# A change to a kernel

A Trainium2 kernel in Tile. Each change is traced through the code before it is run; then its result is given, and at the end why.

## The inputs

From the reference program:

~~~python
D_MODEL = 1024
BATCH = 1
SEQ = 512
DEPTH = 1
DEC_BATCH = 1
DEC_SEQ = 256
PAST_LEN = 128
HEAD_DIM = 64
N_HEADS_A = 8
N_HEADS_B = 4
N_HEADS_TOTAL = N_HEADS_A + N_HEADS_B
DILATED_BRANCHES = ((128, 1), (512, 4), (2048, 16))
A_WIDTH = N_HEADS_A * HEAD_DIM
B_QK_WIDTH = N_HEADS_B * 2 * HEAD_DIM
B_V_WIDTH = N_HEADS_B * 2 * HEAD_DIM
IN_WIDTH = 3 * A_WIDTH + 2 * B_QK_WIDTH + B_V_WIDTH
MIX_WIDTH = A_WIDTH + B_V_WIDTH
NUM_BUCKETS = 32
MAX_DISTANCE = 1024
Q_BLOCK = 128
N_KEYS = 128
N_EXPERTS = N_KEYS * N_KEYS
PEER_HEADS = 8
D_KEY = 256
D_KEY_HALF = D_KEY // 2
PEER_TOPK = 16
TOKEN_CHUNK = 128
NORM_EPS = 1e-6
NEG_INF = -1e30
ATTN_SCALE = HEAD_DIM ** -0.5
kernel_name = 'hymba_dilated_diff_peer_encoder'
_drawn_inputs = setup_inputs
def setup_inputs(seed: int = 0) -> dict:
    key = jax.random.key(seed)
    ks = jax.random.split(key, 20)
    f32 = jnp.float32
    def gain(k, shape):
        return 1.0 + 0.01 * jax.random.normal(k, shape, f32)
    return {
        'x_prompt': jax.random.normal(ks[0], (BATCH, SEQ, D_MODEL), f32),
        'x_sample': jax.random.normal(ks[1], (DEC_BATCH, DEC_SEQ, D_MODEL), f32),
        'rel_bias': 0.1 * jax.random.normal(ks[2], (NUM_BUCKETS, N_HEADS_TOTAL), f32),
        'attn_norm_g': gain(ks[3], (DEPTH, D_MODEL)),
        'w_in': jax.random.normal(ks[4], (DEPTH, D_MODEL, IN_WIDTH), f32) * D_MODEL ** -0.5,
        'q_norm_a': gain(ks[5], (DEPTH, HEAD_DIM)),
        'k_norm_a': gain(ks[6], (DEPTH, HEAD_DIM)),
        'q_norm_b': gain(ks[7], (DEPTH, HEAD_DIM)),
        'k_norm_b': gain(ks[8], (DEPTH, HEAD_DIM)),
        'lambda_q1': 0.1 * jax.random.normal(ks[9], (DEPTH, HEAD_DIM), f32),
        'lambda_k1': 0.1 * jax.random.normal(ks[10], (DEPTH, HEAD_DIM), f32),
        'lambda_q2': 0.1 * jax.random.normal(ks[11], (DEPTH, HEAD_DIM), f32),
        'lambda_k2': 0.1 * jax.random.normal(ks[12], (DEPTH, HEAD_DIM), f32),
        'diff_norm_g': gain(ks[13], (DEPTH, 2 * HEAD_DIM)),
        'w_out': jax.random.normal(ks[14], (DEPTH, MIX_WIDTH, D_MODEL), f32) * MIX_WIDTH ** -0.5,
        'ffn_norm_g': gain(ks[15], (DEPTH, D_MODEL)),
        'peer_w_q': jax.random.normal(ks[16], (DEPTH, D_MODEL, PEER_HEADS * D_KEY), f32) * D_MODEL ** -0.5,
        'peer_sub_keys': jax.random.normal(ks[17], (DEPTH, 2, N_KEYS, D_KEY_HALF), f32) * D_KEY_HALF ** -0.5,
        'peer_u': jax.random.normal(ks[18], (DEPTH, N_EXPERTS, D_MODEL), f32) * D_MODEL ** -0.5,
        'peer_v': jax.random.normal(ks[19], (DEPTH, N_EXPERTS, D_MODEL), f32) * D_MODEL ** -0.5,
    }
def setup_inputs(seed=0):
    import zlib
    import numpy as np
    out = dict(_drawn_inputs(seed))
    spreads = {}
    factors = {'attn_norm_g': 6.214,
     'q_norm_a': 8.0,
     'k_norm_a': 8.0,
     'q_norm_b': 8.0,
     'k_norm_b': 8.0,
     'lambda_q1': 7.3,
     'lambda_k1': 8.0,
     'diff_norm_g': 8.0,
     'ffn_norm_g': 8.0,
     'peer_w_q': 4.334,
     'peer_sub_keys': 4.288,
     'peer_u': 4.779,
     'peer_v': 4.278,
     'lambda_q2': 8.0,
     'lambda_k2': 8.0}
    for name, (base, spread) in spreads.items():
        noise = np.random.default_rng([zlib.crc32(name.encode()), seed]).standard_normal(out[name].shape)
        drawn = base * np.exp(spread * noise) if base else spread * noise
        out[name] = __import__('jax').numpy.asarray(drawn.astype(out[name].dtype))
    for name, factor in factors.items():
        out[name] = (out[name] * factor).astype(out[name].dtype)
    return out
~~~

## The kernel

This version passes the check below.

~~~python
import math
from contextlib import ExitStack
import numpy as np
import concourse.bass as bass
import concourse.tile as tile
from concourse import mybir
from concourse._compat import with_exitstack
F32 = mybir.dt.float32
F32R = mybir.dt.float32r
U32 = mybir.dt.uint32
AF = mybir.ActivationFunctionType
OP = mybir.AluOpType
AX = mybir.AxisListType
PSUM = bass.MemoryType.PSUM
DRAM = bass.MemoryType.DRAM
P = 128
D = 1024
DC = D // P
HD = 64
NHA = 8
NHB = 4
NH = NHA + NHB
TOPK = 16
PH = 8
NK = 128
NPK = PH * TOPK
EPS = 1e-6
SPAN = 512
NREL = 2 * SPAN
LAM0 = 0.8 - 0.6 * math.exp(-0.3 * 0)
SEQS = ((0, 4), (4, 2))
NT = 6
DENSE = 4
@with_exitstack
def tile_kernel(ctx, tc, xs_in, relb, onehot, logm, g1, w_in, gqk, lamv, gdiff, w_out, g2, g2row,
                w_q, skT, uT, uv, out_p, out_s, dbg=None):
    nc = tc.nc
    V, S, G, T = nc.vector, nc.scalar, nc.gpsimd, nc.tensor
    def f(ap):
        return ap.bitcast(F32)
    const = ctx.enter_context(tc.tile_pool(name="const", bufs=1))
    dram = ctx.enter_context(tc.tile_pool(name="dram", bufs=1, space=DRAM))
    def mm3(ps, ah, al, bh, bl, start, stop):
        T.matmul(ps, ah, bh, start=start, stop=False)
        T.matmul(ps, ah, bl, start=False, stop=False)
        T.matmul(ps, al, bh, start=False, stop=stop)
    ident = const.tile([P, P], F32, name="ident")
    G.memset(ident, 0.0)
    G.affine_select(out=ident, in_=ident, compare_op=OP.not_equal, fill=1.0, base=0,
                    pattern=[[-1, P]], channel_multiplier=1)
    iota_r = const.tile([P, P], F32, name="iota_r")
    G.iota(iota_r, pattern=[[1, P]], base=0, channel_multiplier=0, allow_small_or_imprecise_dtypes=True)
    mhalf = const.tile([P, 32], F32, name="mhalf")
    V.memset(mhalf, -0.5)
    g1c = const.tile([P, DC], F32, name="g1c")
    nc.sync.dma_start(g1c, g1)
    g2c = const.tile([P, DC], F32, name="g2c")
    nc.sync.dma_start(g2c, g2)
    gqk_c = const.tile([P, 4], F32, name="gqk_c")
    nc.sync.dma_start(gqk_c, gqk)
    gd_c = const.tile([P, 1], F32, name="gd_c")
    nc.sync.dma_start(gd_c, gdiff)
    V.tensor_scalar(gd_c, gd_c, 1.0 - LAM0, None, op0=OP.mult)
    gq_c = const.tile([P, 2], F32, name="gq_c")
    for m in range(2):
        V.tensor_scalar(gq_c[:, m:m + 1], gqk_c[:, 2 * m:2 * m + 1], HD ** -0.5, None, op0=OP.mult)
    lamc = const.tile([P, 1], F32, name="lamc")
    bias_d = dram.tile([NH, P, NREL], F32, name="bias_d")
    x1_d = [dram.tile([P, D], F32, name=f"x1_d{t}") for t in range(NT)]
    with tc.tile_pool(name="setup", bufs=1) as sp, tc.tile_pool(name="setup_ps", bufs=2, space=PSUM) as pp:
        lv = sp.tile([P, 4, HD], F32, name="lv")
        nc.sync.dma_start(lv, bass.AP(tensor=lamv.tensor, offset=lamv.offset, ap=[[0, P], [HD, 4], [1, HD]]))
        lsum = sp.tile([P, 2], F32, name="lsum")
        lscr = sp.tile([P, 2, HD], F32, name="lscr")
        V.tensor_tensor(lscr[:, 0], lv[:, 0], lv[:, 1], op=OP.mult)
        V.tensor_tensor(lscr[:, 1], lv[:, 2], lv[:, 3], op=OP.mult)
        V.tensor_reduce(lsum, lscr, axis=AX.X, op=OP.add)
        S.activation(lsum, lsum, AF.Exp)
        V.tensor_tensor(lamc, lsum[:, 0:1], lsum[:, 1:2], op=OP.subtract)
        V.tensor_scalar(lamc, lamc, LAM0, None, op0=OP.add)
        rb = sp.tile([32, NH], F32, name="rb")
        nc.sync.dma_start(rb, relb)
        oh = sp.tile([32, NREL], F32, name="oh")
        nc.sync.dma_start(oh, onehot)
        lm = sp.tile([NH, NREL], F32, name="lm")
        nc.sync.dma_start(lm, logm)
        bsum = sp.tile([NH, NREL], F32, name="bsum")
        for m in range(2):
            pb = pp.tile([P, 512], F32, name="pb")
            T.matmul(pb[:NH], rb, oh[:, m * 512:(m + 1) * 512], start=True, stop=True)
            V.tensor_tensor(bsum[:, m * 512:(m + 1) * 512], pb[:NH], lm[:, m * 512:(m + 1) * 512], op=OP.add)
        nc.sync.dma_start(bias_d, bsum[:, None, :].to_broadcast([NH, P, NREL]))
    front = ctx.enter_context(ExitStack())
    ps_mm = front.enter_context(tc.tile_pool(name="ps_mm", bufs=2, space=PSUM))
    ps_o = front.enter_context(tc.tile_pool(name="ps_o", bufs=2, space=PSUM))
    ps_tr = front.enter_context(tc.tile_pool(name="ps_tr", bufs=2, space=PSUM))
    ps_pl = front.enter_context(tc.tile_pool(name="ps_pl", bufs=2, space=PSUM))
    def split(hi, lo, raw, low=None):
        S.copy(hi, raw)
        (low or G).tensor_tensor(lo, raw, f(hi), op=OP.subtract)
    def norm_transpose(xt, gcol, dst_hi, dst_lo, c0, pool, xs_out=None):
        ss = pool.tile([P, 1], F32, name="ss")
        scr = pool.tile([P, D], F32, name="nscr")
        S.activation(scr, xt, AF.Square, accum_out=ss)
        ms = pool.tile([P, 1], F32, name="ms")
        V.tensor_scalar(ms, ss, 1.0 / D, EPS, op0=OP.mult, op1=OP.add)
        rs = pool.tile([P, 1], F32, name="rs")
        G.tensor_tensor(rs, ms, mhalf[:, :1], op=OP.pow)
        xs = xs_out if xs_out is not None else scr
        V.tensor_scalar(xs, xt, rs, None, op0=OP.mult)
        for h in range(2):
            pt = ps_tr.tile([P, 512], F32, name="pt")
            for k in range(4):
                T.transpose(pt[:, k * P:(k + 1) * P], xs[:, (4 * h + k) * P:(4 * h + k + 1) * P], ident)
            for k in range(4):
                d = 4 * h + k
                S.activation(dst_hi[:, d, c0:c0 + P], pt[:, k * P:(k + 1) * P], AF.Copy, scale=gcol[:, d:d + 1])
                V.scalar_tensor_tensor(dst_lo[:, d, c0:c0 + P], pt[:, k * P:(k + 1) * P], gcol[:, d:d + 1],
                                       f(dst_hi[:, d, c0:c0 + P]), op0=OP.mult, op1=OP.subtract)
    seq_of = [(0, t) for t in range(4)] + [(1, t) for t in range(2)]
    at = front.enter_context(ExitStack())
    projp = at.enter_context(tc.tile_pool(name="projp", bufs=1))
    proj = projp.tile([P, NT, 6, 512], F32, name="proj")
    hrs = projp.tile([P, NT, 4, 8], F32, name="hrs")
    xtp = front.enter_context(ExitStack())
    xtpool = xtp.enter_context(tc.tile_pool(name="xtp", bufs=1))
    xT = [[xtpool.tile([P, DC, n * P], F32R, name=f"xT{m}{i}") for i in range(2)]
          for m, (_, n) in enumerate(SEQS)]
    with tc.tile_pool(name="inp", bufs=2) as ip, tc.tile_pool(name="wst", bufs=1) as wp:
        for t in range(NT):
            xt = ip.tile([P, D], F32, name="xt")
            nc.sync.dma_start(xt, xs_in[t * P:(t + 1) * P, :])
            m, tt = seq_of[t]
            norm_transpose(xt, g1c, xT[m][0], xT[m][1], tt * P, ip)
        for nb in range(6):
            wh, wl = [], []
            for hf in range(2):
                raw = wp.tile([P, 4, 512], F32, name="wraw", bufs=2)
                nc.sync.dma_start(raw, w_in[hf * 512:(hf + 1) * 512, nb * 512:(nb + 1) * 512]
                                  .rearrange("(k p) n -> p k n", p=P))
                h_ = wp.tile([P, 4, 512], F32R, name="wh", bufs=3)
                l_ = wp.tile([P, 4, 512], F32R, name="wl", bufs=3)
                for k in range(4):
                    split(h_[:, k], l_[:, k], raw[:, k])
                wh.append(h_)
                wl.append(l_)
            for t in range(NT):
                m, tt = seq_of[t]
                cs = slice(tt * P, (tt + 1) * P)
                ps = ps_mm.tile([P, 512], F32, name="pmm")
                for d in range(DC):
                    mm3(ps, xT[m][0][:, d, cs], xT[m][1][:, d, cs], wh[d // 4][:, d % 4], wl[d // 4][:, d % 4],
                        d == 0, d == DC - 1)
                S.copy(proj[:, t, nb], ps)
                if nb in (2, 5):
                    continue
                qb = nb if nb < 2 else nb - 1
                sq = ip.tile([P, 8, HD], F32, name="sq")
                S.activation(sq.rearrange("p h d -> p (h d)"), ps, AF.Square)
                hs = ip.tile([P, 8], F32, name="hs")
                V.tensor_reduce(hs, sq, axis=AX.X, op=OP.add)
                V.tensor_scalar(hs, hs, 1.0 / HD, EPS, op0=OP.mult, op1=OP.add)
                G.tensor_tensor(hrs[:, t, qb], hs, mhalf[:, :8], op=OP.pow)
    xtp.close()
    mixs = ctx.enter_context(ExitStack())
    mixp = mixs.enter_context(tc.tile_pool(name="mixp", bufs=1, side="right"))
    mixT = [mixp.tile([P, DC, n * P], F32, name=f"mixT{m}") for m, (_, n) in enumerate(SEQS)]
    with tc.tile_pool(name="att", bufs=2) as ap_, tc.tile_pool(name="att1", bufs=1) as ap1:
        def qk_planes(t0, n, blk, col, gq, gk):
            qh = ap_.tile([P, 512], F32R, name="qh", bufs=4)
            kh = ap_.tile([P, 512], F32R, name="kh", bufs=4)
            kl = ap_.tile([P, 512], F32R, name="kl", bufs=4)
            w = n * P
            pq = ps_pl.tile([P, 512], F32, name="pl")
            pk = ps_pl.tile([P, 512], F32, name="pl")
            for pd, b, e in ((pq, blk, V), (pk, blk + 1, G)):
                qb = b if b < 2 else b - 1
                dup = ap_.tile([P, 4, 2, HD], F32, name=f"dup{b % 3}")
                e.tensor_tensor(dup[:, :n], proj[:, t0:t0 + n, b, None, col:col + HD].to_broadcast([P, n, 2, HD]),
                                hrs[:, t0:t0 + n, qb, col // HD, None, None].to_broadcast([P, n, 2, HD]), op=OP.mult)
                for i in range(n):
                    T.transpose(pd[:, i * P:(i + 1) * P], dup[:, i].rearrange("p a d -> p (a d)"), ident)
            S.activation(kh[:, :w], pk[:, :w], AF.Copy, scale=gk)
            V.scalar_tensor_tensor(kl[:, :w], pk[:, :w], gk, f(kh[:, :w]), op0=OP.mult, op1=OP.subtract)
            S.activation(qh[:, :w], pq[:, :w], AF.Copy, scale=gq)
            V.scalar_tensor_tensor(qh[HD:, :w], pq[HD:, :w], gq[HD:], f(qh[HD:, :w]), op0=OP.mult, op1=OP.subtract)
            return qh, kh, kl
        def probs(planes, q, n, toe):
            qh, kh, kl = planes
            w = n * P
            ps = ps_mm.tile([P, 512], F32, name="pmm")
            T.matmul(ps[:, :w], qh[:, q * P:(q + 1) * P], kh[:, :w], start=True, stop=False)
            T.matmul(ps[:, :w], qh[:, q * P:(q + 1) * P], kl[:, :w], start=False, stop=True)
            sc = ap_.tile([P, 512], F32, name="sc", bufs=4)
            mx = ap_.tile([P, 1], F32, name="mx", bufs=8)
            V.tensor_tensor_reduce(sc[:, :w], ps[:, :w], toe[:, 384 - P * q:384 - P * q + w], -1.0, 3.0e38,
                                   OP.add, OP.min, mx)
            pr = ap_.tile([P, 512], F32, name="pr", bufs=4)
            sm = ap_.tile([P, 1], F32, name="sm", bufs=8)
            S.activation(pr[:, :w], sc[:, :w], AF.Exp, bias=mx, scale=-1.0, accum_out=sm)
            rc = ap_.tile([P, 1], F32, name="rc", bufs=8)
            V.reciprocal(rc, sm)
            return pr, rc
        def transpose_probs(pr, q, n):
            pth = ap_.tile([P, 4, P], F32R, name="pth", bufs=4)
            ptl = ap_.tile([P, 4, P], F32R, name="ptl", bufs=4)
            pt = ps_tr.tile([P, 512], F32, name="pt")
            for k in range(n):
                T.transpose(pt[:, k * P:(k + 1) * P], pr[:, k * P:(k + 1) * P], ident)
            ptv = pt[:, :n * P].rearrange("p (k q) -> p k q", q=P)
            S.copy(pth[:, :n], ptv)
            V.tensor_tensor(ptl[:, :n], ptv, f(pth[:, :n]), op=OP.subtract)
            return pth, ptl
        def toeplitz(h):
            toe = ap_.tile([P, 896], F32, name="toe")
            nc.sync.dma_start(toe, bass.AP(tensor=bias_d.tensor, offset=bias_d.offset + h * P * NREL + 127,
                                           ap=[[NREL - 1, P], [1, 896]]))
            return toe
        for m, (t0, n) in enumerate(SEQS):
            w = n * P
            vh = ap1.tile([P, 4, 512], F32R, tag="vh", name="vah")
            vl = ap1.tile([P, 4, 512], F32R, tag="vl", name="val")
            for i in range(n):
                split(vh[:, i], vl[:, i], proj[:, t0 + i, 2])
            for pair in range(4):
                for hh in range(2):
                    h = 2 * pair + hh
                    po = ps_o.tile([P, 512], F32, name="pmm")
                    toe = toeplitz(h)
                    planes = qk_planes(t0, n, 0, h * HD, gq_c[:, 0:1], gqk_c[:, 1:2])
                    for q in range(n):
                        pr, rc = probs(planes, q, n, toe)
                        pn = ap_.tile([P, 512], F32, name="pn", bufs=4)
                        G.tensor_scalar(pn[:, :w], pr[:, :w], rc, 1.0, op0=OP.mult, op1=OP.mult)
                        pth, ptl = transpose_probs(pn, q, n)
                        vc = slice(pair * P, (pair + 1) * P)
                        for k in range(n):
                            mm3(po[:, q * P:(q + 1) * P], vh[:, k, vc], vl[:, k, vc], pth[:, k], ptl[:, k],
                                k == 0, k == n - 1)
                    hs = slice(hh * HD, (hh + 1) * HD)
                    S.copy(mixT[m][hs, pair, :w], po[hs, :w])
            bh = ap1.tile([P, 4, 512], F32R, tag="vh", name="vbh")
            bl = ap1.tile([P, 4, 512], F32R, tag="vl", name="vbl")
            for i in range(n):
                split(bh[:, i], bl[:, i], proj[:, t0 + i, 5])
            for h in range(NHB):
                toe = toeplitz(NHA + h)
                pl1 = qk_planes(t0, n, 3, (2 * h) * HD, gq_c[:, 1:2], gqk_c[:, 3:4])
                pl2 = qk_planes(t0, n, 3, (2 * h + 1) * HD, gq_c[:, 1:2], gqk_c[:, 3:4])
                po = ps_o.tile([P, 512], F32, name="pmm")
                for q in range(n):
                    p1, r1 = probs(pl1, q, n, toe)
                    p2, r2 = probs(pl2, q, n, toe)
                    pn = ap_.tile([P, 512], F32, name="pn", bufs=4)
                    G.tensor_scalar(pn[:, :w], p2[:, :w], r2, lamc, op0=OP.mult, op1=OP.mult)
                    V.scalar_tensor_tensor(pn[:, :w], p1[:, :w], r1, pn[:, :w], op0=OP.mult, op1=OP.subtract)
                    pth, ptl = transpose_probs(pn, q, n)
                    qs = slice(q * P, (q + 1) * P)
                    for k in range(n):
                        mm3(po[:, qs], pth[:, k], ptl[:, k], bh[:, k, h * P:(h + 1) * P],
                            bl[:, k, h * P:(h + 1) * P], k == 0, k == n - 1)
                pov = po[:, :w].rearrange("p (q d) -> p q d", d=P)
                sq = ap_.tile([P, 4, P], F32, name="osq")
                S.activation(sq[:, :n].rearrange("p q d -> p (q d)"), po[:, :w], AF.Square)
                hs = ap_.tile([P, 4], F32, name="ohs")
                V.tensor_reduce(hs[:, :n], sq[:, :n], axis=AX.X, op=OP.add)
                V.tensor_scalar(hs[:, :n], hs[:, :n], 1.0 / P, EPS, op0=OP.mult, op1=OP.add)
                hr = ap_.tile([P, 4], F32, name="ohr")
                G.tensor_tensor(hr[:, :n], hs[:, :n], mhalf[:, :n], op=OP.pow)
                on = ap_.tile([P, 4, P], F32, name="on")
                V.tensor_tensor(on[:, :n], pov, hr[:, :n, None].to_broadcast([P, n, P]), op=OP.mult)
                pt = ps_tr.tile([P, 512], F32, name="pt")
                for q in range(n):
                    T.transpose(pt[:, q * P:(q + 1) * P], on[:, q], ident)
                S.activation(mixT[m][:, 4 + h, :w], pt[:, :w], AF.Copy, scale=gd_c)
    at.close()
    late = ctx.enter_context(tc.tile_pool(name="late", bufs=1, side="left"))
    x2T = [[late.tile([P, DC, n * P], F32R, name=f"x2T{m}{i}") for i in range(2)] for m, (_, n) in enumerate(SEQS)]
    x2 = [late.tile([P, D], F32, name=f"x2_{t}") for t in range(NT)]
    if dbg is not None and "mix" in dbg:
        for m, (t0, n) in enumerate(SEQS):
            nc.sync.dma_start(dbg["mix"][:, :, t0 * P:(t0 + n) * P], mixT[m])
    with tc.tile_pool(name="outp", bufs=2) as op_, tc.tile_pool(name="wo", bufs=1) as wp:
        g2b = op_.tile([P, D], F32, name="g2b", bufs=1)
        nc.sync.dma_start(g2b, bass.AP(tensor=g2row.tensor, offset=g2row.offset, ap=[[0, P], [1, D]]))
        oh_ = wp.tile([P, DC, D], F32R, name="woh")
        ol_ = wp.tile([P, DC, D], F32R, name="wol")
        for d in range(DC):
            raw = op_.tile([P, D], F32, name="woraw")
            nc.sync.dma_start(raw, w_out[d * P:(d + 1) * P, :])
            split(oh_[:, d], ol_[:, d], raw)
        for t in range(NT):
            m, tt = seq_of[t]
            cs = slice(tt * P, (tt + 1) * P)
            xt = op_.tile([P, D], F32, name="xt2", bufs=1)
            nc.sync.dma_start(xt, xs_in[t * P:(t + 1) * P, :])
            x1 = op_.tile([P, D], F32, name="x1")
            mh = op_.tile([P, DC, P], F32R, name="mh", bufs=1)
            ml = op_.tile([P, DC, P], F32R, name="ml", bufs=1)
            split(mh, ml, mixT[m][:, :, cs])
            for h in range(2):
                hs = slice(h * 512, (h + 1) * 512)
                ps = ps_mm.tile([P, 512], F32, name="pmm")
                for d in range(DC):
                    mm3(ps, mh[:, d], ml[:, d], oh_[:, d, hs], ol_[:, d, hs],
                        d == 0, d == DC - 1)
                V.tensor_tensor(x1[:, hs], ps, xt[:, hs], op=OP.add)
            nc.sync.dma_start(x1_d[t], x1)
            norm_transpose(x1, g2c, x2T[m][0], x2T[m][1], tt * P, op_, xs_out=x2[t])
            G.tensor_tensor(x2[t], x2[t], g2b, op=OP.mult)
    if dbg is not None and "x1" in dbg:
        for t in range(NT):
            nc.sync.dma_start(dbg["x1"][t * P:(t + 1) * P], x1_d[t])
    mixs.close()
    eidx = [late.tile([P, NPK], U32, name=f"eidx{t}") for t in range(NT)]
    gate = [late.tile([P, NPK], F32, name=f"gate{t}") for t in range(NT)]
    with tc.tile_pool(name="rt1", bufs=1) as rp1:
      with tc.tile_pool(name="rt", bufs=2) as rp:
        sk = [rp1.tile([P, 2, P], F32R, name=f"sk{i}") for i in range(2)]
        skr = rp1.tile([P, 2, P], F32, name="skr")
        nc.sync.dma_start(skr, skT.rearrange("z k n -> k z n"))
        split(sk[0], sk[1], skr)
        tv = [rp1.tile([P, PH, 2, TOPK], F32, name=f"tv{t}") for t in range(NT)]
        ti = [rp1.tile([P, PH, 2, TOPK], U32, name=f"ti{t}") for t in range(NT)]
        for wb in range(8):
            raw = rp.tile([P, DC, 256], F32, name="wqraw")
            nc.sync.dma_start(raw, w_q[:, wb * 256:(wb + 1) * 256].rearrange("(k p) n -> p k n", p=P))
            qh_ = rp.tile([P, DC, 256], F32R, name="wqh")
            ql_ = rp.tile([P, DC, 256], F32R, name="wql")
            for d in range(0, DC, 2):
                split(qh_[:, d:d + 2], ql_[:, d:d + 2], raw[:, d:d + 2])
            for pz in (2 * wb, 2 * wb + 1):
                p_, z = divmod(pz, 2)
                ws = slice(z * P, (z + 1) * P)
                qT = {}
                for m, (t0, n) in enumerate(SEQS):
                    w = n * P
                    ps = ps_mm.tile([P, 512], F32, name="pmm")
                    for d in range(DC):
                        mm3(ps[:, :w], qh_[:, d, ws], ql_[:, d, ws], x2T[m][0][:, d], x2T[m][1][:, d],
                            d == 0, d == DC - 1)
                    hh = rp.tile([P, 512], F32R, name=f"qTh{m}")
                    ll = rp.tile([P, 512], F32R, name=f"qTl{m}")
                    S.copy(hh[:, :w], ps[:, :w])
                    V.tensor_tensor(ll[:, :w], ps[:, :w], f(hh[:, :w]), op=OP.subtract)
                    pt = ps_tr.tile([P, 512], F32, name="pt")
                    for i in range(n):
                        cs = slice(i * P, (i + 1) * P)
                        mm3(pt[:, cs], hh[:, cs], ll[:, cs], sk[0][:, z], sk[1][:, z], True, True)
                    sc = rp.tile([P, 4, NK], F32, name=f"sc{m}", bufs=4)
                    S.copy(sc[:, :n].rearrange("p t k -> p (t k)"), pt[:, :w])
                    for i in range(n):
                        t = t0 + i
                        a, b = tv[t][:, p_, z, 0:8], tv[t][:, p_, z, 8:16]
                        s2 = rp.tile([P, NK], F32, name="s2", bufs=3)
                        V.max(a, sc[:, i])
                        V.max_index(ti[t][:, p_, z, 0:8], a, sc[:, i])
                        V.match_replace(s2, a, sc[:, i], -3.0e38)
                        V.max(b, s2)
                        V.max_index(ti[t][:, p_, z, 8:16], b, s2)
      with tc.tile_pool(name="rt2", bufs=2) as rp:
        for t in range(NT):
            cand = rp.tile([P, PH, TOPK, TOPK], F32, name="cand")
            G.tensor_tensor(cand, tv[t][:, :, 0, :, None].to_broadcast([P, PH, TOPK, TOPK]),
                            tv[t][:, :, 1, None, :].to_broadcast([P, PH, TOPK, TOPK]), op=OP.add)
            best = rp.tile([P, PH, TOPK], F32, name="best")
            pos = rp.tile([P, PH, TOPK], U32, name="pos")
            for p_ in range(PH):
                cf = cand[:, p_].rearrange("p a b -> p (a b)")
                a, b = best[:, p_, 0:8], best[:, p_, 8:16]
                V.max(a, cf)
                V.max_index(pos[:, p_, 0:8], a, cf)
                c2 = rp.tile([P, 256], F32, name="c2", bufs=3)
                V.match_replace(c2, a, cf, -3.0e38)
                V.max(b, c2)
                V.max_index(pos[:, p_, 8:16], b, c2)
            g_ = gate[t].rearrange("p (a b) -> p a b", b=TOPK)
            V.tensor_tensor(g_, best, best[:, :, 0:1].to_broadcast([P, PH, TOPK]), op=OP.subtract)
            S.activation(gate[t], gate[t], AF.Exp)
            gs = rp.tile([P, PH], F32, name="gs")
            V.tensor_reduce(gs, g_, axis=AX.X, op=OP.add)
            gr = rp.tile([P, PH], F32, name="gr")
            V.reciprocal(gr, gs)
            V.tensor_tensor(g_, g_, gr[:, :, None].to_broadcast([P, PH, TOPK]), op=OP.mult)
            tif = rp.tile([P, PH, 2, TOPK], F32, name="tif")
            V.tensor_copy(tif, ti[t])
            kk = rp.tile([P, 2, PH, TOPK], U32, name="kk")
            V.tensor_scalar(kk[:, 0], pos, 4, None, op0=OP.logical_shift_right)
            V.tensor_scalar(kk[:, 1], pos, 15, None, op0=OP.bitwise_and)
            kf = rp.tile([P, 2, PH, TOPK], F32, name="kf")
            V.tensor_copy(kf, kk)
            ij = rp.tile([P, 2, PH, TOPK], F32, name="ij")
            for z in range(2):
                eq = rp.tile([P, PH, TOPK, TOPK], F32, name="eq")
                V.tensor_tensor(eq, kf[:, z, :, :, None].to_broadcast([P, PH, TOPK, TOPK]),
                                iota_r[:, None, None, :TOPK].to_broadcast([P, PH, TOPK, TOPK]), op=OP.is_equal)
                G.tensor_tensor(eq, eq, tif[:, :, z, None, :].to_broadcast([P, PH, TOPK, TOPK]), op=OP.mult)
                V.tensor_reduce(ij[:, z], eq, axis=AX.X, op=OP.add)
            ef = rp.tile([P, NPK], F32, name="ef")
            V.scalar_tensor_tensor(ef, ij[:, 0].rearrange("p a b -> p (a b)"), float(NK),
                                   ij[:, 1].rearrange("p a b -> p (a b)"), op0=OP.mult, op1=OP.add)
            V.tensor_copy(eidx[t], ef)
    if dbg is not None and "eidx" in dbg:
        for t in range(NT):
            nc.sync.dma_start(dbg["eidx"][t * P:(t + 1) * P], eidx[t])
            nc.sync.dma_start(dbg["gate"][t * P:(t + 1) * P], gate[t])
    front.close()
    with tc.tile_pool(name="ga", bufs=2) as gp:
        for t in range(NT):
            acc = gp.tile([P, D], F32, name="acc")
            nc.sync.dma_start(acc, x1_d[t])
            for b in range(0, NPK, 4):
                rows = []
                h = gp.tile([P, 4], F32, name="h", bufs=4)
                wgt = gp.tile([P, 4], F32, name="wgt", bufs=4)
                for k in range(4):
                    r = gp.tile([P, 2 * D], F32, name="row", bufs=9)
                    G.indirect_dma_start(out=r, out_offset=None, in_=uv,
                                         in_offset=bass.IndirectOffsetOnAxis(ap=eidx[t][:, b + k:b + k + 1], axis=0))
                    scr = gp.tile([P, D], F32, name="gscr")
                    V.tensor_tensor_reduce(scr, r[:, :D], x2[t], 1.0, 0.0, OP.mult, OP.add, h[:, k:k + 1])
                    rows.append(r)
                S.activation(wgt, h, AF.Gelu)
                V.tensor_tensor(wgt, wgt, gate[t][:, b:b + 4], op=OP.mult)
                for k in range(4):
                    V.scalar_tensor_tensor(acc, rows[k][:, D:], wgt[:, k:k + 1], acc, op0=OP.mult, op1=OP.add)
            dst = out_p[t * P:(t + 1) * P] if t < 4 else out_s[(t - 4) * P:(t - 3) * P]
            nc.sync.dma_start(dst, acc)
def _constants():
    rel = np.arange(NREL) - (SPAN - 1)
    n = np.abs(rel)
    nb, me = 16, 8
    large = me + (np.log(np.maximum(n, 1).astype(np.float32) / np.float32(me))
                  / np.float32(math.log(1024 / me)) * np.float32(nb - me)).astype(np.int32)
    large = np.minimum(large, nb - 1)
    bucket = (rel > 0).astype(np.int32) * nb + np.where(n < me, n, large)
    onehot = (bucket[None, :] == np.arange(32)[:, None]).astype(np.float32)
    mult = sum(((rel % d == 0) & (n <= w // 2)).astype(np.int32) for w, d in ((128, 1), (512, 4), (2048, 16)))
    row = np.where(mult > 0, np.log(np.maximum(mult, 1)), -1e30).astype(np.float32)
    logm = np.zeros((NH, NREL), np.float32)
    logm[:NHA] = row
    return onehot, logm
def _layout(inputs):
    a = {k: np.asarray(v) for k, v in inputs.items()}
    onehot, logm = _constants()
    c = np.ascontiguousarray
    return dict(
        xs_in=np.concatenate([a["x_prompt"].reshape(-1, D), a["x_sample"].reshape(-1, D)], 0),
        relb=c(a["rel_bias"]), onehot=onehot, logm=logm,
        g1=c(a["attn_norm_g"].reshape(DC, P).T),
        w_in=c(a["w_in"][0]),
        gqk=c(np.stack([np.concatenate([a[k][0], a[k][0]]) for k in ("q_norm_a", "k_norm_a", "q_norm_b", "k_norm_b")], 1)),
        lamv=c(np.concatenate([a[k] for k in ("lambda_q1", "lambda_k1", "lambda_q2", "lambda_k2")], 0)),
        gdiff=c(a["diff_norm_g"].reshape(P, 1)),
        w_out=c(a["w_out"][0]),
        g2=c(a["ffn_norm_g"].reshape(DC, P).T),
        g2row=c(a["ffn_norm_g"]),
        w_q=c(a["peer_w_q"][0]),
        skT=c(a["peer_sub_keys"][0].transpose(0, 2, 1)),
        uT=c(a["peer_u"][0].reshape(NK, NK, DC, P).transpose(1, 3, 2, 0)),
        uv=np.concatenate([a["peer_u"][0], a["peer_v"][0]], 1),
    )
def kernel(**inputs):
    import concourse.bacc as bacc
    from concourse.bass_utils import run_bass_kernel_spmd
    arrs = _layout(inputs)
    nc = bacc.Bacc("TRN2", target_bir_lowering=False, num_devices=1)
    arrays, args = {}, []
    for name, a in arrs.items():
        arrays[f"in_{name}_dram"] = a
        args.append(nc.dram_tensor(f"in_{name}_dram", a.shape, mybir.dt.from_np(a.dtype), kind="ExternalInput").ap())
    shapes = [(512, D), (256, D)]
    for i, s in enumerate(shapes):
        args.append(nc.dram_tensor(f"out_{i}_dram", s, F32, kind="ExternalOutput").ap())
    with tile.TileContext(nc) as tc:
        tile_kernel(tc, *args)
    r = run_bass_kernel_spmd(nc, [arrays], core_ids=[0])
    return (r.results[0]["out_0_dram"].reshape(1, 512, D), r.results[0]["out_1_dram"].reshape(1, 256, D))
~~~

## The check

Each version is built for the chip and then run in the instruction-level simulator with its race detector on. The run must end, and the outputs must be finite and agree with the reference within bounds. A version can fail by a data race, a semaphore race, a deadlock, NaN or inf, wrong values, a read of memory that it has not written, or a refusal by the build. The simulator fills memory that was never written with NaN and refuses most reads of bytes that still belong to an earlier tile. Tile gives a tile its slot at its first write; tiles of one tag take their slots in the order in which the code first writes them, while other ready work may be reordered; a deadlock over slots is found when the kernel is built. The race detector takes semaphore waits and drains, with what follows from them, as order. Queue order serves between TensorE's matmuls and transposes, except in the row-tile case below; on another engine it does not order a compute instruction's write after an earlier compute instruction's read, whatever the distance. It also counts as data races, when nothing orders them, two engines on one PSUM bank and 32-partition quadrant, reads included; two matmuls from different row tiles of one tiling mode into one bank and quadrant; and two Pool instructions in which different Q7 cores both read or both write the same 16 partitions, the cores being counted from each operand's start partition. A wait on an engine's compute instruction covers its earlier compute instructions. Most reads of SBUF or PSUM bytes last written under another tensor's name are refused, padding included.

## Change 1, to the kernel above

~~~diff
--- before.py
+++ after.py
@@ -275,8 +275,14 @@
                 S.activation(mixT[m][:, 4 + h, :w], pt[:, :w], AF.Copy, scale=gd_c)
     at.close()
     late = ctx.enter_context(tc.tile_pool(name="late", bufs=1, side="left"))
-    x2T = [[late.tile([P, DC, n * P], F32R, name=f"x2T{m}{i}") for i in range(2)] for m, (_, n) in enumerate(SEQS)]
-    x2 = [late.tile([P, D], F32, name=f"x2_{t}") for t in range(NT)]
+    x2p = [late.tile([P, DC, 512], F32R, name=f"x2p{i}") for i in range(2)]
+    x2r = {t: late.tile([P, D], F32, name=f"x2r{t}") for t in (4, 5)}
+    eidx = {t: late.tile([P, NPK], U32, name=f"eidx{t}") for t in (4, 5)}
+    gate = {t: late.tile([P, NPK], F32, name=f"gate{t}") for t in (4, 5)}
+    mid = ctx.enter_context(ExitStack())
+    midp = mid.enter_context(tc.tile_pool(name="midp", bufs=1, side="left"))
+    x2s = [midp.tile([P, DC, 256], F32R, name=f"x2s{i}") for i in range(2)]
+    x2T = [x2p, x2s]
     if dbg is not None and "mix" in dbg:
         for m, (t0, n) in enumerate(SEQS):
             nc.sync.dma_start(dbg["mix"][:, :, t0 * P:(t0 + n) * P], mixT[m])
@@ -306,126 +312,218 @@
                         d == 0, d == DC - 1)
                 V.tensor_tensor(x1[:, hs], ps, xt[:, hs], op=OP.add)
             nc.sync.dma_start(x1_d[t], x1)
-            norm_transpose(x1, g2c, x2T[m][0], x2T[m][1], tt * P, op_, xs_out=x2[t])
-            G.tensor_tensor(x2[t], x2[t], g2b, op=OP.mult)
+            norm_transpose(x1, g2c, x2T[m][0], x2T[m][1], tt * P, op_, xs_out=x2r.get(t))
+            if t in x2r:
+                G.tensor_tensor(x2r[t], x2r[t], g2b, op=OP.mult)
     if dbg is not None and "x1" in dbg:
         for t in range(NT):
             nc.sync.dma_start(dbg["x1"][t * P:(t + 1) * P], x1_d[t])
     mixs.close()
-    eidx = [late.tile([P, NPK], U32, name=f"eidx{t}") for t in range(NT)]
-    gate = [late.tile([P, NPK], F32, name=f"gate{t}") for t in range(NT)]
-    with tc.tile_pool(name="rt1", bufs=1) as rp1:
-      with tc.tile_pool(name="rt", bufs=2) as rp:
-        sk = [rp1.tile([P, 2, P], F32R, name=f"sk{i}") for i in range(2)]
-        skr = rp1.tile([P, 2, P], F32, name="skr")
-        nc.sync.dma_start(skr, skT.rearrange("z k n -> k z n"))
-        split(sk[0], sk[1], skr)
-        tv = [rp1.tile([P, PH, 2, TOPK], F32, name=f"tv{t}") for t in range(NT)]
-        ti = [rp1.tile([P, PH, 2, TOPK], U32, name=f"ti{t}") for t in range(NT)]
-        for wb in range(8):
-            raw = rp.tile([P, DC, 256], F32, name="wqraw")
-            nc.sync.dma_start(raw, w_q[:, wb * 256:(wb + 1) * 256].rearrange("(k p) n -> p k n", p=P))
-            qh_ = rp.tile([P, DC, 256], F32R, name="wqh")
-            ql_ = rp.tile([P, DC, 256], F32R, name="wql")
-            for d in range(0, DC, 2):
-                split(qh_[:, d:d + 2], ql_[:, d:d + 2], raw[:, d:d + 2])
-            for pz in (2 * wb, 2 * wb + 1):
-                p_, z = divmod(pz, 2)
-                ws = slice(z * P, (z + 1) * P)
-                qT = {}
-                for m, (t0, n) in enumerate(SEQS):
-                    w = n * P
-                    ps = ps_mm.tile([P, 512], F32, name="pmm")
-                    for d in range(DC):
-                        mm3(ps[:, :w], qh_[:, d, ws], ql_[:, d, ws], x2T[m][0][:, d], x2T[m][1][:, d],
-                            d == 0, d == DC - 1)
-                    hh = rp.tile([P, 512], F32R, name=f"qTh{m}")
-                    ll = rp.tile([P, 512], F32R, name=f"qTl{m}")
-                    S.copy(hh[:, :w], ps[:, :w])
-                    V.tensor_tensor(ll[:, :w], ps[:, :w], f(hh[:, :w]), op=OP.subtract)
-                    pt = ps_tr.tile([P, 512], F32, name="pt")
-                    for i in range(n):
-                        cs = slice(i * P, (i + 1) * P)
-                        mm3(pt[:, cs], hh[:, cs], ll[:, cs], sk[0][:, z], sk[1][:, z], True, True)
-                    sc = rp.tile([P, 4, NK], F32, name=f"sc{m}", bufs=4)
-                    S.copy(sc[:, :n].rearrange("p t k -> p (t k)"), pt[:, :w])
-                    for i in range(n):
-                        t = t0 + i
-                        a, b = tv[t][:, p_, z, 0:8], tv[t][:, p_, z, 8:16]
-                        s2 = rp.tile([P, NK], F32, name="s2", bufs=3)
-                        V.max(a, sc[:, i])
-                        V.max_index(ti[t][:, p_, z, 0:8], a, sc[:, i])
-                        V.match_replace(s2, a, sc[:, i], -3.0e38)
-                        V.max(b, s2)
-                        V.max_index(ti[t][:, p_, z, 8:16], b, s2)
-      with tc.tile_pool(name="rt2", bufs=2) as rp:
-        for t in range(NT):
-            cand = rp.tile([P, PH, TOPK, TOPK], F32, name="cand")
-            G.tensor_tensor(cand, tv[t][:, :, 0, :, None].to_broadcast([P, PH, TOPK, TOPK]),
-                            tv[t][:, :, 1, None, :].to_broadcast([P, PH, TOPK, TOPK]), op=OP.add)
-            best = rp.tile([P, PH, TOPK], F32, name="best")
-            pos = rp.tile([P, PH, TOPK], U32, name="pos")
-            for p_ in range(PH):
-                cf = cand[:, p_].rearrange("p a b -> p (a b)")
-                a, b = best[:, p_, 0:8], best[:, p_, 8:16]
-                V.max(a, cf)
-                V.max_index(pos[:, p_, 0:8], a, cf)
-                c2 = rp.tile([P, 256], F32, name="c2", bufs=3)
-                V.match_replace(c2, a, cf, -3.0e38)
-                V.max(b, c2)
-                V.max_index(pos[:, p_, 8:16], b, c2)
-            g_ = gate[t].rearrange("p (a b) -> p a b", b=TOPK)
-            V.tensor_tensor(g_, best, best[:, :, 0:1].to_broadcast([P, PH, TOPK]), op=OP.subtract)
-            S.activation(gate[t], gate[t], AF.Exp)
-            gs = rp.tile([P, PH], F32, name="gs")
-            V.tensor_reduce(gs, g_, axis=AX.X, op=OP.add)
-            gr = rp.tile([P, PH], F32, name="gr")
-            V.reciprocal(gr, gs)
-            V.tensor_tensor(g_, g_, gr[:, :, None].to_broadcast([P, PH, TOPK]), op=OP.mult)
-            tif = rp.tile([P, PH, 2, TOPK], F32, name="tif")
-            V.tensor_copy(tif, ti[t])
-            kk = rp.tile([P, 2, PH, TOPK], U32, name="kk")
-            V.tensor_scalar(kk[:, 0], pos, 4, None, op0=OP.logical_shift_right)
-            V.tensor_scalar(kk[:, 1], pos, 15, None, op0=OP.bitwise_and)
-            kf = rp.tile([P, 2, PH, TOPK], F32, name="kf")
-            V.tensor_copy(kf, kk)
-            ij = rp.tile([P, 2, PH, TOPK], F32, name="ij")
-            for z in range(2):
-                eq = rp.tile([P, PH, TOPK, TOPK], F32, name="eq")
-                V.tensor_tensor(eq, kf[:, z, :, :, None].to_broadcast([P, PH, TOPK, TOPK]),
-                                iota_r[:, None, None, :TOPK].to_broadcast([P, PH, TOPK, TOPK]), op=OP.is_equal)
-                G.tensor_tensor(eq, eq, tif[:, :, z, None, :].to_broadcast([P, PH, TOPK, TOPK]), op=OP.mult)
-                V.tensor_reduce(ij[:, z], eq, axis=AX.X, op=OP.add)
-            ef = rp.tile([P, NPK], F32, name="ef")
-            V.scalar_tensor_tensor(ef, ij[:, 0].rearrange("p a b -> p (a b)"), float(NK),
-                                   ij[:, 1].rearrange("p a b -> p (a b)"), op0=OP.mult, op1=OP.add)
+    sk = [midp.tile([P, 2, P], F32R, name=f"sk{i}") for i in range(2)]
+    skr = midp.tile([P, 2, P], F32, name="skr")
+    nc.sync.dma_start(skr, skT.rearrange("z k n -> k z n"))
+    split(sk[0], sk[1], skr)
+    tv = [midp.tile([P, PH, 2, TOPK], F32, name=f"tv{t}") for t in range(NT)]
+    ti = [midp.tile([P, PH, 2, TOPK], U32, name=f"ti{t}") for t in range(NT)]
+    rp = mid.enter_context(tc.tile_pool(name="rt", bufs=2))
+    rq = mid.enter_context(tc.tile_pool(name="rt2", bufs=1))
+    def route_keys(m):
+        t0, n = SEQS[m]
+        w = n * P
+        for pz in range(2 * PH):
+            p_, z = divmod(pz, 2)
+            raw = rp.tile([P, DC, P], F32, name="wqraw")
+            nc.sync.dma_start(raw, w_q[:, pz * P:(pz + 1) * P].rearrange("(k p) n -> p k n", p=P))
+            qh_ = rp.tile([P, DC, P], F32R, name="wqh")
+            ql_ = rp.tile([P, DC, P], F32R, name="wql")
+            split(qh_, ql_, raw)
+            ps = ps_mm.tile([P, 512], F32, name="pmm")
+            for d in range(DC):
+                mm3(ps[:, :w], qh_[:, d], ql_[:, d], x2T[m][0][:, d], x2T[m][1][:, d], d == 0, d == DC - 1)
+            hh = rp.tile([P, 512], F32R, name="qTh")
+            ll = rp.tile([P, 512], F32R, name="qTl")
+            S.copy(hh[:, :w], ps[:, :w])
+            V.tensor_tensor(ll[:, :w], ps[:, :w], f(hh[:, :w]), op=OP.subtract)
+            pt = ps_tr.tile([P, 512], F32, name="pt")
+            for i in range(n):
+                cs = slice(i * P, (i + 1) * P)
+                mm3(pt[:, cs], hh[:, cs], ll[:, cs], sk[0][:, z], sk[1][:, z], True, True)
+            sc = rp.tile([P, 4, NK], F32, name="rsc", bufs=4)
+            S.copy(sc[:, :n].rearrange("p t k -> p (t k)"), pt[:, :w])
+            for i in range(n):
+                t = t0 + i
+                a, b = tv[t][:, p_, z, 0:8], tv[t][:, p_, z, 8:16]
+                s2 = rp.tile([P, NK], F32, name="s2")
+                V.max(a, sc[:, i])
+                V.max_index(ti[t][:, p_, z, 0:8], a, sc[:, i])
+                V.match_replace(s2, a, sc[:, i], -3.0e38)
+                V.max(b, s2)
+                V.max_index(ti[t][:, p_, z, 8:16], b, s2)
+    def route_pairs(t, g_out):
+        cand = rq.tile([P, PH, TOPK, TOPK], F32, name="cand")
+        G.tensor_tensor(cand, tv[t][:, :, 0, :, None].to_broadcast([P, PH, TOPK, TOPK]),
+                        tv[t][:, :, 1, None, :].to_broadcast([P, PH, TOPK, TOPK]), op=OP.add)
+        best = rq.tile([P, PH, TOPK], F32, name="best", bufs=2)
+        pos = rq.tile([P, PH, TOPK], U32, name="pos", bufs=2)
+        for p_ in range(PH):
+            cf = cand[:, p_].rearrange("p a b -> p (a b)")
+            a, b = best[:, p_, 0:8], best[:, p_, 8:16]
+            V.max(a, cf)
+            V.max_index(pos[:, p_, 0:8], a, cf)
+            c2 = rq.tile([P, 256], F32, name="c2", bufs=2)
+            V.match_replace(c2, a, cf, -3.0e38)
+            V.max(b, c2)
+            V.max_index(pos[:, p_, 8:16], b, c2)
+        g_ = g_out.rearrange("p (a b) -> p a b", b=TOPK)
+        V.tensor_tensor(g_, best, best[:, :, 0:1].to_broadcast([P, PH, TOPK]), op=OP.subtract)
+        S.activation(g_out, g_out, AF.Exp)
+        gs = rq.tile([P, PH], F32, name="gs", bufs=2)
+        V.tensor_reduce(gs, g_, axis=AX.X, op=OP.add)
+        gr = rq.tile([P, PH], F32, name="gr", bufs=2)
+        V.reciprocal(gr, gs)
+        V.tensor_tensor(g_, g_, gr[:, :, None].to_broadcast([P, PH, TOPK]), op=OP.mult)
+        tif = rq.tile([P, PH, 2, TOPK], F32, name="tif", bufs=2)
+        V.tensor_copy(tif, ti[t])
+        kk = rq.tile([P, 2, PH, TOPK], U32, name="kk", bufs=2)
+        V.tensor_scalar(kk[:, 0], pos, 4, None, op0=OP.logical_shift_right)
+        V.tensor_scalar(kk[:, 1], pos, 15, None, op0=OP.bitwise_and)
+        kf = rq.tile([P, 2, PH, TOPK], F32, name="kf", bufs=2)
+        V.tensor_copy(kf, kk)
+        ij = rq.tile([P, 2, NPK], F32, name="ij", bufs=2)
+        for z in range(2):
+            eq = rq.tile([P, PH, TOPK, TOPK], F32, name="eq", bufs=2)
+            V.tensor_tensor(eq, kf[:, z, :, :, None].to_broadcast([P, PH, TOPK, TOPK]),
+                            iota_r[:, None, None, :TOPK].to_broadcast([P, PH, TOPK, TOPK]), op=OP.is_equal)
+            G.tensor_tensor(eq, eq, tif[:, :, z, None, :].to_broadcast([P, PH, TOPK, TOPK]), op=OP.mult)
+            V.tensor_reduce(ij[:, z].rearrange("p (a b) -> p a b", b=TOPK), eq, axis=AX.X, op=OP.add)
+        return ij
+    TB = 32
+    g_d = dram.tile([DENSE * P // TB, P, NK, TB], F32, name="g_d")
+    route_keys(0)
+    with tc.tile_pool(name="gm", bufs=2) as gm:
+        tsel = gm.tile([P, 3, 512], F32, name="tsel", bufs=1)
+        nsel = gm.tile([P, 512], F32, name="nsel", bufs=1)
+        for t in range(DENSE):
+            gt = gm.tile([P, NPK], F32, name="gt")
+            ij = route_pairs(t, gt)
+            pt = ps_tr.tile([P, 512], F32, name="pt")
+            for k, src in enumerate((ij[:, 0], ij[:, 1], gt)):
+                T.transpose(pt[:, k * P:(k + 1) * P], src, ident)
+            S.copy(tsel[:, :, t * P:(t + 1) * P], pt[:, :3 * P].rearrange("p (k c) -> p k c", c=P))
+            S.activation(nsel[:, t * P:(t + 1) * P], pt[:, :P], AF.Copy, scale=-1.0)
+            for tb in range(P // TB):
+                gb = gm.tile([P, NK, TB], F32, name="gb")
+                for c4 in range(TB // 4):
+                    c0 = t * P + tb * TB + c4 * 4
+                    oi = gm.tile([P, 4, P], F32, name="oi", bufs=4)
+                    oj = gm.tile([P, 4, P], F32, name="oj", bufs=4)
+                    on_act = c4 % 2 == 0
+                    if on_act:
+                        sq = gm.tile([P, 4, P], F32, name="isq", bufs=2)
+                        for c in range(4):
+                            S.activation(sq[:, c], iota_r, AF.Square, bias=nsel[:, c0 + c:c0 + c + 1])
+                        S.activation(oi, sq, AF.Relu, bias=1.0, scale=-1.0)
+                    for c in range(4):
+                        cc = c0 + c
+                        if not on_act:
+                            G.tensor_scalar(oi[:, c], iota_r, tsel[:, 0, cc:cc + 1], 1.0, op0=OP.is_equal, op1=OP.mult)
+                        V.tensor_scalar(oj[:, c], iota_r, tsel[:, 1, cc:cc + 1], tsel[:, 2, cc:cc + 1],
+                                        op0=OP.is_equal, op1=OP.mult)
+                    pg = ps_o.tile([P, 4, P], F32, tag="po", name="pg")
+                    for c in range(4):
+                        T.matmul(pg[:, c], oi[:, c], oj[:, c], start=True, stop=True)
+                    S.copy(gb[:, :, c4 * 4:c4 * 4 + 4].rearrange("p j t -> p t j"), pg)
+                nc.sync.dma_start(g_d[t * (P // TB) + tb], gb)
+        route_keys(1)
+        for t in (4, 5):
+            ij = route_pairs(t, gate[t])
+            ef = rq.tile([P, NPK], F32, name="ef", bufs=2)
+            V.scalar_tensor_tensor(ef, ij[:, 0], float(NK), ij[:, 1], op0=OP.mult, op1=OP.add)
             V.tensor_copy(eidx[t], ef)
-    if dbg is not None and "eidx" in dbg:
-        for t in range(NT):
-            nc.sync.dma_start(dbg["eidx"][t * P:(t + 1) * P], eidx[t])
-            nc.sync.dma_start(dbg["gate"][t * P:(t + 1) * P], gate[t])
+    mid.close()
     front.close()
-    with tc.tile_pool(name="ga", bufs=2) as gp:
-        for t in range(NT):
-            acc = gp.tile([P, D], F32, name="acc")
-            nc.sync.dma_start(acc, x1_d[t])
-            for b in range(0, NPK, 4):
-                rows = []
-                h = gp.tile([P, 4], F32, name="h", bufs=4)
-                wgt = gp.tile([P, 4], F32, name="wgt", bufs=4)
-                for k in range(4):
-                    r = gp.tile([P, 2 * D], F32, name="row", bufs=9)
-                    G.indirect_dma_start(out=r, out_offset=None, in_=uv,
-                                         in_offset=bass.IndirectOffsetOnAxis(ap=eidx[t][:, b + k:b + k + 1], axis=0))
-                    scr = gp.tile([P, D], F32, name="gscr")
-                    V.tensor_tensor_reduce(scr, r[:, :D], x2[t], 1.0, 0.0, OP.mult, OP.add, h[:, k:k + 1])
-                    rows.append(r)
-                S.activation(wgt, h, AF.Gelu)
-                V.tensor_tensor(wgt, wgt, gate[t][:, b:b + 4], op=OP.mult)
-                for k in range(4):
-                    V.scalar_tensor_tensor(acc, rows[k][:, D:], wgt[:, k:k + 1], acc, op0=OP.mult, op1=OP.add)
-            dst = out_p[t * P:(t + 1) * P] if t < 4 else out_s[(t - 4) * P:(t - 3) * P]
-            nc.sync.dma_start(dst, acc)
+    JB = 4
+    dp = ctx.enter_context(tc.tile_pool(name="dense", bufs=2))
+    gp = ctx.enter_context(tc.tile_pool(name="gath", bufs=2))
+    ps_u = ctx.enter_context(tc.tile_pool(name="ps_u", bufs=2, space=PSUM))
+    ps_b = ctx.enter_context(tc.tile_pool(name="ps_b", bufs=2, space=PSUM))
+    ps_y = ctx.enter_context(tc.tile_pool(name="ps_y", bufs=1, space=PSUM))
+    py = [ps_y.tile([P, 512], F32, name=f"py{d}") for d in range(4)]
+    yacc = dp.tile([P, 4, 512], F32, name="yacc", bufs=1)
+    vrows = uv.rearrange("(i j) d -> j i d", j=NK)
+    for jb in range(NK // JB):
+        gblk = dp.tile([P, DENSE * P // TB, JB, TB], F32, name="gblk")
+        nc.sync.dma_start(gblk, g_d[:, :, jb * JB:(jb + 1) * JB, :].rearrange("b i j t -> i b j t"))
+        pend = []
+        for jj in range(JB):
+            j = jb * JB + jj
+            ur = dp.tile([P, DC, P], F32, name="ur")
+            nc.sync.dma_start(ur, uT[j])
+            uh = dp.tile([P, DC, P], F32R, name="uh")
+            ul = dp.tile([P, DC, P], F32R, name="ul")
+            split(uh, ul, ur, G)
+            pu = ps_u.tile([P, 512], F32, name="pu")
+            for d in range(DC):
+                mm3(pu, uh[:, d], ul[:, d], x2p[0][:, d], x2p[1][:, d], d == 0, d == DC - 1)
+            ge = dp.tile([P, 512], F32, name="ge")
+            S.activation(ge, pu, AF.Gelu)
+            V.tensor_tensor(ge.rearrange("p (b t) -> p b t", t=TB), ge.rearrange("p (b t) -> p b t", t=TB),
+                            gblk[:, :, jj], op=OP.mult)
+            wh = dp.tile([P, 512], F32R, name="wh", bufs=5)
+            wl = dp.tile([P, 512], F32R, name="wl", bufs=5)
+            split(wh, wl, ge, V)
+            vr = dp.tile([P, D], F32, name="vr")
+            nc.sync.dma_start(vr, vrows[j, :, D:])
+            va = [dp.tile([P, 512], F32R, name=f"va{i}") for i in range(2)]
+            vb = [dp.tile([P, 512], F32R, name=f"vb{i}", bufs=6) for i in range(2)]
+            split(va[0], va[1], vr[:, :512], V)
+            split(vb[0], vb[1], vr[:, 512:], V)
+            for d in range(4):
+                ds_ = slice(d * P, (d + 1) * P)
+                mm3(py[d], va[0][:, ds_], va[1][:, ds_], wh, wl, j == 0, j == NK - 1)
+            pend.append((vb, wh, wl))
+        for d in range(4):
+            ds_ = slice(d * P, (d + 1) * P)
+            pb = ps_b.tile([P, 512], F32, name="pb")
+            for k, (vb, wh, wl) in enumerate(pend):
+                mm3(pb, vb[0][:, ds_], vb[1][:, ds_], wh, wl, k == 0, k == JB - 1)
+            if jb == 0:
+                V.tensor_copy(yacc[:, d], pb)
+            else:
+                V.tensor_tensor(yacc[:, d], pb, yacc[:, d], op=OP.add)
+    for t in (4, 5):
+        acc = gp.tile([P, D], F32, name="acc")
+        nc.sync.dma_start(acc, x1_d[t])
+        for b in range(0, NPK, 2):
+            rows = []
+            h = gp.tile([P, 2], F32, name="h", bufs=4)
+            wgt = gp.tile([P, 2], F32, name="wgt", bufs=4)
+            for k in range(2):
+                r = gp.tile([P, 2 * D], F32, name="row", bufs=4)
+                G.indirect_dma_start(out=r, out_offset=None, in_=uv,
+                                     in_offset=bass.IndirectOffsetOnAxis(ap=eidx[t][:, b + k:b + k + 1], axis=0))
+                scr = gp.tile([P, D], F32, name="gscr", bufs=1)
+                V.tensor_tensor_reduce(scr, r[:, :D], x2r[t], 1.0, 0.0, OP.mult, OP.add, h[:, k:k + 1])
+                rows.append(r)
+            S.activation(wgt, h, AF.Gelu)
+            V.tensor_tensor(wgt, wgt, gate[t][:, b:b + 2], op=OP.mult)
+            for k in range(2):
+                V.scalar_tensor_tensor(acc, rows[k][:, D:], wgt[:, k:k + 1], acc, op0=OP.mult, op1=OP.add)
+        nc.sync.dma_start(out_s[(t - 4) * P:(t - 3) * P], acc)
+    for d in range(4):
+        ysb = dp.tile([P, 512], F32, name="ge")
+        S.copy(ysb, py[d])
+        py[d] = ysb
+    yT = [py[d] for d in range(4)] + [yacc[:, d] for d in range(4)]
+    for t in range(DENSE):
+        x1 = gp.tile([P, D], F32, name="acc")
+        nc.sync.dma_start(x1, x1_d[t])
+        for h in range(2):
+            pt = ps_u.tile([P, 512], F32, name="pu")
+            for k in range(4):
+                T.transpose(pt[:, k * P:(k + 1) * P], yT[4 * h + k][:, t * P:(t + 1) * P], ident)
+            V.tensor_tensor(x1[:, h * 512:(h + 1) * 512], pt, x1[:, h * 512:(h + 1) * 512], op=OP.add)
+        nc.sync.dma_start(out_p[t * P:(t + 1) * P], x1)
 def _constants():
     rel = np.arange(NREL) - (SPAN - 1)
     n = np.abs(rel)
@@ -472,7 +570,7 @@
     shapes = [(512, D), (256, D)]
     for i, s in enumerate(shapes):
         args.append(nc.dram_tensor(f"out_{i}_dram", s, F32, kind="ExternalOutput").ap())
-    with tile.TileContext(nc) as tc:
+    with tile.TileContext(nc, schedule_with_timeline_sim=True) as tc:
         tile_kernel(tc, *args)
     r = run_bass_kernel_spmd(nc, [arrays], core_ids=[0])
     return (r.results[0]["out_0_dram"].reshape(1, 512, D), r.results[0]["out_1_dram"].reshape(1, 256, D))
~~~

### Trace

1. The diff, in order.
   - `late` shrinks to `x2p`, `x2r`, and `eidx`/`gate` for tiles 4 and 5. A new pool `midp` holds `x2s`, and later `sk`, `skr`, `tv`, `ti`.
   - The out-projection loop passes `xs_out=x2r.get(t)`, so tiles 0..3 use `nscr`.
   - Routing becomes `route_keys(m)` and `route_pairs(t, g_out)`, with pools `rt` and `rt2` kept open in `mid`.
   - A pool `gm` builds dense gate matrices and stores them into DRAM tile `g_d`. PSUM tag `po` is new in `ps_o`.
   - After `mid.close()` and `front.close()`, pools `dense`, `gath`, `ps_u`, `ps_b`, `ps_y` carry the dense expert loop, the gather for tiles 4 and 5, and a tail that copies `py` into SBUF and transposes it.
   - The context is built with `schedule_with_timeline_sim=True`.

2. Space during out-projection, per partition.
   - `const`: 512 + 512 + 128, plus six small tiles padded to 32, is 1344.
   - `late`: 2*16384 + 2*4096 + 4*512 = 43008.
   - `midp`, full: 2*8192 + 3*1024 + 12*1024 = 31744.
   - `mixp`: 24576. `wo`: 65536.
   - `outp`: `g2b` 4096, `woraw` 8192, `xt2` 4096, `x1` 8192, `mh` and `ml` 8192, `nscr` 8192, three statistics 192, together 41152.
   - The sum is 207360 bytes. The Trainium skill's SBUF page gives 224 KiB active less 16 KiB of descriptor scratch, about 208 KiB, or 212992 bytes. This phase fits with about 5,500 bytes left.

3. Space while `gm` is open. `mixs.close()` and `at.close()` have already run, so `const`, `late`, `midp`, `rt`, `rt2` and `gm` remain. Both `rt` and `rt2` enter through `mid.enter_context`, and `mid.close()` stands after the `gm` block.
   - `rt`: `wqraw`, `wqh`, `wql` at 4096 times 2 each is 24576. `qTh` and `qTl` at 2048 times 2 each is 8192. `rsc` at 2048 times 4 is 8192. `s2` is 1024. The total is 41984.
   - `rt2`: `cand` 8192, `best` 1024, `pos` 1024, `c2` 2048, `gs` and `gr` 128, `tif` 2048, `kk` 2048, `kf` 2048, `ij` 2048, `eq` 16384, `ef` 1024. The total is 38016.
   - `gm`: `tsel` 3*512*4 = 6144, `nsel` 2048, `gt` 1024, `gb` 128*32*4 = 16384 times 2 = 32768, `oi` 8192, `oj` 8192, `isq` 4096. The total is 62464.
   - The sum is 1344 + 43008 + 31744 + 41984 + 38016 + 62464 = 218560 bytes, or 213.4 KiB. The total is about 5,700 bytes above the usable space of about 212,800 bytes.

4. Could the sum count something already gone? `route_keys(1)` runs inside the `gm` block and uses every `rt` tag; `route_pairs(4, ...)` uses every `rt2` tag. `x2s` is read by `route_keys(1)`. `tv` and `ti` have one tag per tile, since each is named `tv{t}` or `ti{t}`, and tiles 4 and 5 are written only then. `late` tiles `x2p` and `x2r` are read after `mid.close()`. No pool in the list has closed. Dropping `ef` and both `nsel` and `gt` as a margin removes 4096 bytes, still short of about 5,700. The overflow stands against the stated capacity.

5. Is that capacity consistent with the earlier kernel? Its projection phase holds 1344 + 73728 + 768 + 49152, plus `inp` at about 20.7 KiB and `wst` at 65536, near 206.6 KiB. Its out-projection phase with the whole of `late` comes to 1344 + 79872 + 24576 + 41152 + 65536 = 212480 bytes. Both lie below 212992, so neither shows more room than about 208 KiB.

6. Dense phase space. `dense`: `yacc` 8 KiB, `gblk` 16, `ur`/`uh`/`ul` 24, `ge` 4, `wh`/`wl` 20, `vr` 8, `va` 8, `vb` 24, so 112 KiB. `gath`: `acc` 8, `row` 32, `gscr` 4, and small tiles. With `const` and `late` this is about 200 KiB. It fits.

7. PSUM. In the front phase the new tag `po` joins `pmm` in `ps_o`, each with 2 slots. The other three pools take 2 each, so `ps_mm` 2, `ps_o` 4, `ps_tr` 2, `ps_pl` 2 make 10 banks if both tags of `ps_o` are held at once. Is the old tag really `pmm`? The attention code writes `po = ps_o.tile([P, 512], F32, name="pmm")` without a `tag=`. The page on Tile says the default tag is the variable name, which there is `po`. `pg` names `tag="po"`. Under that reading the tag is shared and the front phase takes 8 banks. If the name decided, it would be 10 of 8, also a refusal. Which reading the builder takes is not settled by the printed lines, so this place is only a second possible refusal. In the dense phase `ps_u` 2 + `ps_b` 2 + `ps_y` 4 = 8 banks fits.

8. Values in the gate build. For c = 0, `sq` is (iota - i)^2 and `Relu(1 - sq)` is 1 at i and 0 elsewhere, matching `is_equal`. `pg[:, c]` is oi.T @ oj, but its contraction runs over the partition, here the 128 selected pairs. The transposes put pairs on partitions and tokens on columns, so `tsel[:, 0, cc]` is the pair's i for one token. The sum over pairs gives G[i, j]. The closing line is `T.matmul(pg[:, c], oi[:, c], oj[:, c], start=True, stop=True)`: each c writes its own 128 columns and completes before the next flag clear, so no partial sum is lost.

9. Dense accumulation. `py[d]` starts at `j == 0` and stops at `j == NK - 1`, one bank each. `vb`, `wh`, `wl` are held over four trips: `vb` has 6 slots and `wh`/`wl` have 5, enough for `JB` = 4. `vrows` selects row i*128 + j, and `uT[j]` has i last, consistent with `gblk` partition i.

10. Tail. `ysb = dp.tile([P, 512], F32, name="ge")` is created for d = 0..3 and all four are read later through `yT`. The pool has 2 buffers, under tag `ge` or `ysb` alike. The third copy needs the slot of `ysb` 0, whose last reader is the transpose at t = 3, h = 0. Can that transpose run first? `pt` has 2 slots, and `pt` at t = 1, h = 1 must wait until `pt` at t = 0, h = 0 or at t = 1, h = 0 has finished k = 2, which reads `yT[2]`, the third `ysb`. Copy 2 waits for transposes at t = 2 and 3, and these wait for a transpose that reads copy 2. The cycle has no exit, so a build that reached scheduling of the tail would find a deadlock.

11. Ranking. The `gm` block exceeds the usable SBUF by about 5,700 bytes and stands earlier in the kernel than the tail. The slot cycle needs the scheduler to reach the last copies. Both are certain on every schedule if capacity is as stated. The forecast is a refusal for lack of space; the deadlock over the four `ysb` tiles is the alternative if the limit or placement differs.

Verdict before the run: the build refuses it (chance of passing: 3 in 100).

### Result

The version was refused by the build.

~~~text
ValueError: Not enough space for pool "ps_pl" with 4 kb per partition, max_allocated=0 in MemoryType.PSUM. There was 0 banks left
  Pool allocated at kernel.py:97
  line 574, in kernel: tile_kernel(tc, *args)
~~~

## Trying a fix

Step 7's second reading is confirmed: `ps_mm` 2, two-tag `ps_o` 4 and `ps_tr` 2 consume all 8 banks, leaving `ps_pl` "0 banks" for its 4 kb. `pg` must reuse tag `pmm`. Steps 4 and 10 also need cures: one `eq` slot and four `ge` slots.

~~~diff
--- before.py
+++ after.py
@@ -392,5 +392,5 @@
         ij = rq.tile([P, 2, NPK], F32, name="ij", bufs=2)
         for z in range(2):
-            eq = rq.tile([P, PH, TOPK, TOPK], F32, name="eq", bufs=2)
+            eq = rq.tile([P, PH, TOPK, TOPK], F32, name="eq")
             V.tensor_tensor(eq, kf[:, z, :, :, None].to_broadcast([P, PH, TOPK, TOPK]),
                             iota_r[:, None, None, :TOPK].to_broadcast([P, PH, TOPK, TOPK]), op=OP.is_equal)
@@ -430,5 +430,5 @@
                         V.tensor_scalar(oj[:, c], iota_r, tsel[:, 1, cc:cc + 1], tsel[:, 2, cc:cc + 1],
                                         op0=OP.is_equal, op1=OP.mult)
-                    pg = ps_o.tile([P, 4, P], F32, tag="po", name="pg")
+                    pg = ps_o.tile([P, 4, P], F32, tag="pmm", name="pg")
                     for c in range(4):
                         T.matmul(pg[:, c], oi[:, c], oj[:, c], start=True, stop=True)
@@ -466,5 +466,5 @@
             for d in range(DC):
                 mm3(pu, uh[:, d], ul[:, d], x2p[0][:, d], x2p[1][:, d], d == 0, d == DC - 1)
-            ge = dp.tile([P, 512], F32, name="ge")
+            ge = dp.tile([P, 512], F32, name="ge", bufs=4)
             S.activation(ge, pu, AF.Gelu)
             V.tensor_tensor(ge.rearrange("p (b t) -> p b t", t=TB), ge.rearrange("p (b t) -> p b t", t=TB),
@@ -512,5 +512,5 @@
         nc.sync.dma_start(out_s[(t - 4) * P:(t - 3) * P], acc)
     for d in range(4):
-        ysb = dp.tile([P, 512], F32, name="ge")
+        ysb = dp.tile([P, 512], F32, name="ge", bufs=4)
         S.copy(ysb, py[d])
         py[d] = ysb
~~~

Sharing `pmm` returns the front pools to 8 banks. One `eq` slot lowers the `gm` phase from 218560 to 210368 bytes, below 212992. Four `ge` slots keep every `ysb` live through the transposes and raise the dense phase to 208448 bytes. The remaining risk is a later fault that the refusal hid, in the new dense path or its scheduling; the recounted shapes and slots show none. Chance of passing: 80 in 100.

The patched version passed the check.

The pass bears out that the shared tag brings the front pools down to 8 banks, so the patch cures the fault for the check; it was not run on a chip. It gives up the gate matrices' own PSUM slots and the second `eq` slot, hence some possible overlap. The space and slot hunks were not run alone, so their need is argued from the sums and the cycle, not proven.

## Why change 1 failed

The rule for the tiles of this kernel is that a tile with a `name` and no `tag` takes its tag from that `name`, not from the Python variable it is assigned to. It comes from the refusal together with the passing run after `tag="pmm"`. Before the change, every tile of `ps_o` carried `name="pmm"`, so the pool had one tag and the four front pools took two banks each. The Trainium skill's PSUM page gives the limit of 8 banks per partition.

On a chip. The build refuses this version, so no program exists and nothing reaches a chip.

On a chip. The build refuses this version, so no program exists and nothing reaches a chip.

The trace in hindsight. Step 7 named the reported fault as "10 of 8, also a refusal" but left the tag rule open, and its "not settled by the printed lines" is false. The kernel that passes makes `pq` and `pk` in `ps_pl`, both with `name="pl"`; tags by variable would take 4 banks there and 10 in all, so the step's 8 banks under that reading is false too. Step 4 itself counts `tv{t}` and `ti{t}` by name. Its "`route_pairs(4, ...)` uses every `rt2` tag" is too wide: `ef` is made by the loop after that call, still inside the `gm` block, so the sum does not change. The verdict's refusal came true, while its reason, step 3's SBUF sum, was not the one reported. Step 5's "about 20.7 KiB" for `inp` is wrong: 20736 bytes are 20.25 KiB, and the phase sums to 211264 bytes, about 206.3 KiB, still below 212992. Step 8's "For c = 0" should name even `c4`, since the code has `on_act = c4 % 2 == 0`. Step 11's forecast is wrong: it names only the deadlock as "the alternative" to the SBUF refusal, and the PSUM refusal came. The sum of step 3 and the slot cycle of step 10 stand on recount, but neither is what the message reports, and the patched version has neither.

To carry over. When a change adds a tile to a PSUM pool, compare its `tag`, or its `name` where it has no `tag`, with those of the pool's other tiles. Then recount the banks against 8: each tag takes its `bufs` times the banks of its largest tile, summed over all pools open together.
